# A change to a kernel

A Trainium2 kernel in raw Bass. Each change is traced through the code before it is run; then its result is given, and at the end why.

## The inputs

From the reference program:

~~~python
D_MODEL = 1024
BATCH = 1
SEQ = 1024
DEPTH = 1
DEC_BATCH = 1
DEC_SEQ = 64
PAST_LEN = 512
CHUNK = 64
RWKV_HEADS = 8
RWKV_HD = 64
RWKV_W = RWKV_HEADS * RWKV_HD
DECAY_LORA = 64
AAA_LORA = 64
GATE_LORA = 128
RWKV_SIZES = (RWKV_W, RWKV_W, RWKV_W, DECAY_LORA, AAA_LORA, GATE_LORA)
RWKV_COLS = 3 * RWKV_W + DECAY_LORA + AAA_LORA + GATE_LORA
GN_EPS = 64e-5
SWA_HEADS = 8
SWA_KV_HEADS = 2
SWA_GROUP = SWA_HEADS // SWA_KV_HEADS
SWA_HD = 64
WINDOW = 128
BAND_CHUNKS = WINDOW // CHUNK
MEM_TOKENS = 256
MEM_HEADS = 4
MEM_HD = 128
MEM_W = MEM_HEADS * MEM_HD
N_BRANCH = 3
BR_W = 512
IN_SIZES = (RWKV_COLS, SWA_HEADS * SWA_HD, SWA_KV_HEADS * SWA_HD, SWA_KV_HEADS * SWA_HD, MEM_W, N_BRANCH * D_MODEL)
IN_COLS = RWKV_COLS + SWA_HEADS * SWA_HD + 2 * SWA_KV_HEADS * SWA_HD + MEM_W + N_BRANCH * D_MODEL
D_FF = 2816
CONV_W = 3
RMS_EPS = 1e-6
kernel_name = 'hybrid_rwkv7_swa_sink_mem_convffn_step'
~~~

The reference program's inputs, by name, type and shape:

~~~text
x_prompt: float32 [1, 1024, 1024]
x_sample: float32 [1, 64, 1024]
cache_swa_k: float32 [1, 1, 128, 2, 64]
cache_swa_v: float32 [1, 1, 128, 2, 64]
cache_mem_k: float32 [1, 1, 256, 4, 128]
cache_mem_v: float32 [1, 1, 256, 4, 128]
state_rwkv: float32 [1, 1, 8, 64, 64]
state_shift: float32 [1, 1, 1, 1792]
state_conv: float32 [1, 1, 2, 2816]
mem_prompt: float32 [1, 256, 1024]
norm1_g: float32 [1, 1024]
w_in: float32 [1, 1024, 6144]
rwkv_mu: float32 [1, 1792]
rwkv_w0: float32 [1, 512]
rwkv_w2: float32 [1, 64, 512]
rwkv_a0: float32 [1, 512]
rwkv_a2: float32 [1, 64, 512]
rwkv_g2: float32 [1, 128, 512]
rwkv_kk: float32 [1, 512]
rwkv_ka: float32 [1, 512]
rwkv_rk: float32 [1, 8, 64]
rwkv_ln_g: float32 [1, 512]
rwkv_ln_b: float32 [1, 512]
swa_qn_g: float32 [1, 64]
swa_kn_g: float32 [1, 64]
swa_sink: float32 [1, 8]
mem_norm_g: float32 [1, 1024]
w_mem_kv: float32 [1, 1024, 1024]
mem_qn_g: float32 [1, 128]
mem_kn_g: float32 [1, 128]
w_branch: float32 [1, 3, 512, 1024]
w_out: float32 [1, 1024, 1024]
norm2_g: float32 [1, 1024]
w_up: float32 [1, 1024, 5632]
conv_w: float32 [1, 3, 2816]
conv_b: float32 [1, 2816]
w_down: float32 [1, 2816, 1024]
~~~

## The kernel

This version passes the check below. Parts that the changes do not touch are left out, as marked.

~~~python
from contextlib import ExitStack
import numpy as np
import concourse.bass as bass
from concourse import mybir
F32 = mybir.dt.float32
F32R = mybir.dt.float32r
ACT = mybir.ActivationFunctionType
ALU = mybir.AluOpType
AX = mybir.AxisListType
P = 128
D = 1024
DT = D // P
SEQ, DEC = 1024, 64
CHUNK = 64
WINDOW = 128
KEYS = WINDOW + CHUNK
FF = 2816
FT = FF // P
MEM = 256
R_TILES = 14
A_TILES = 10
GROUPS = ((0, 576), (576, 512))
PROMPT_END = SEQ - GROUPS[1][0]
# ... lines 24 to 45 left out
def cols(tensor, tiles, start, n):
    if isinstance(start, int):
        return tensor[:, tiles, start:start + n]
    return tensor[:, tiles, bass.ds(start, n)]
def copy(eng, dst, src):
    return eng.tensor_scalar(dst, src, 1.0, None, ALU.mult)
# ... lines 52 to 59 left out
        for sem in self.sems:
            self.nc.gpsimd.sem_clear(sem)
        return out
    def sb(self, name, shape, dtype=F32):
        return self.stack.enter_context(self.nc.sbuf_tensor(f"{self.tag}_{name}", shape, dtype))
    def ps(self, name, shape):
        return self.stack.enter_context(self.nc.psum_tensor(f"{self.tag}_{name}", shape, F32))
# ... lines 67 to 76 left out
def vec(c, name, i=0, n=1):
    a = VEC[name][0] + i
    return c.vecs[:, a:a + n]
# ... lines 80 to 82 left out
        sq, total = f.sb("sq", [P, DT, T]), f.sb("total", [P, T])
        xs, y, t = f.sb("xs", [P, T]), f.sb("y", [P, T]), f.sb("t", [P, T])
        xn = f.sb("xn", [P, 3, T])
        ps = f.ps("ps", [P, nb, 512])
# ... lines 87 to 138 left out
def dense_phase(nc, c, tag, T, steps, body, epilogue, slots=2, act_lag=1, store=None):
# ... lines 140 to 143 left out
    with Phase(nc, tag) as f:
# ... lines 145 to 218 left out
        def _(pe):
            def step(i, first):
                for b, (_, kt, x_hi, x_lo, begins, ends) in enumerate(body):
# ... lines 222 to 225 left out
                    for n in range(nb):
                        out = sums[:, a % 2, n, 0:nt]
                        for k in range(kt):
# ... lines 229 to 233 left out
                            mm = pe.matmul(out, wl, xh, start=False, stop=(ends and k == kt - 1))
# ... lines 235 to 250 left out
    body = [((w_at + s, w), DT, c.x_hi, c.x_lo, True, True) for s in range(2)]
    dense_phase(nc, c, tag, T, tiles // 2, body, epilogue)
def rsqrt_act(act, c, xs, t, y, root, r0, xs_ready, n0, scaled=False):
    act.wait_ge(xs_ready, n0)
    act.activation(t, xs, ACT.Ln, scale=LN_SCALE if scaled else 1.0).then_inc(root, 1)
    act.wait_ge(root, r0 + 1)
    act.activation(y, t, ACT.Exp, scale=-0.5,
                   **({"bias": vec(c, "log_half_scale")} if scaled else {})).then_inc(root, 1)
# ... lines 259 to 266 left out
def memory_phase(nc, c):
    with Phase(nc, "mem") as g:
        mem = g.sb("mem", [P, DT, MEM])
        m_hi, m_lo = g.sb("m_hi", [P, DT, MEM], F32R), g.sb("m_lo", [P, DT, MEM], F32R)
        mk = g.sb("mk", [P, 4, MEM])
# ... lines 272 to 283 left out
        body = [((s, c.a["w_mk"]), DT, m_hi, m_lo, True, True) for s in range(2)]
        dense_phase(nc, c, "mem2", MEM, 2, body, epilogue)
        with Phase(nc, "mem3") as f:
# ... lines 287 to 289 left out
            mv = f.sb("mv", [P, 2, 512])
            ps, pv = f.ps("ps", [P, 2, 512]), f.ps("pv", [P, 2, 512])
# ... lines 292 to 310 left out
            def _(pool):
                pool.wait_ge(hi_done, 1)
                pool.tensor_tensor(w_lo[:, :, :], raw[:, :, :], w_hi[:, :, :].bitcast(F32),
                                   ALU.subtract).then_inc(lo_done, 1)
            @block.tensor
            def _(pe):
                pe.wait_ge(squared, 1)
                for n in range(2):
                    mm = pe.matmul(ps[:, n, :], c.ones[:, :], sq[:, 2 * n:2 * n + 2, :].rearrange("p a t -> p (a t)"),
                                   start=True, stop=True)
                mm.then_inc(mean, 1)
                pe.wait_ge(lo_done, 1)
                for n in range(2):
                    tok = slice(n * P, (n + 1) * P)
                    for k in range(DT):
                        pe.matmul(pv[:, n, :], m_hi[:, k, tok], w_hi[:, k, :], start=(k == 0), stop=False)
                        pe.matmul(pv[:, n, :], m_hi[:, k, tok], w_lo[:, k, :], start=False, stop=False)
                        mm = pe.matmul(pv[:, n, :], m_lo[:, k, tok], w_hi[:, k, :], start=False, stop=(k == DT - 1))
                mm.then_inc(mv_sum, 1)
            @block.vector
            def _(dve):
                dve.wait_ge(mean, 1)
                dve.tensor_scalar(xs[:, :, :].rearrange("p (n a) t -> p n (a t)", n=2), ps[:, :, :], 1.0 / P, RMS_EPS,
                                  ALU.mult, ALU.add).then_inc(newton, 1)
                rsqrt_dve(dve, xs[:, :, :], t[:, :, :], y[:, :, :], root, 0, newton, 1)
                dve.scalar_tensor_tensor(mk[:, :, :], mk[:, :, :], vec(c, "mkn"), y[:, :, :], ALU.mult,
                                         ALU.mult).then_inc(newton, 1)
                dve.wait_ge(mv_sum, 1)
                dve.tensor_copy(mv[:, :, :], pv[:, :, :]).then_inc(mv_out, 1)
def attention_prep(nc, c, tag, g, T, pa, kw, vw):
# ... lines 341 to 343 left out
    prompt = T if g == 0 else PROMPT_END
    with Phase(nc, tag) as f:
        sq = f.sb("sq", [P, 2, T])
        xs, t, y = (f.sb(n, [P, n_n, T]) for n in ("xs", "t", "y"))
        ps = f.ps("ps", [P, 2, 2, 512])
        squared, ss, ss_read = f.sem("squared"), f.sem("ss"), f.sem("ss_read")
        root, newton, done, out, v_done, cache = (
            f.sem(n) for n in ("root", "newton", "done", "out", "v_done", "cache"))
        block = f.block()
        @block.sync
        def _(sp):
            if g == 1:
                w0 = WINDOW + PROMPT_END
                sp.dma_start(kw[:, w0:w0 + WINDOW], c.a["cache_k"]).then_inc(cache, 16)
                sp.dma_start(vw[:, w0:w0 + WINDOW], c.a["cache_v"]).then_inc(cache, 16)
# ... lines 359 to 361 left out
                for dst, src in (("o_kp", kw[:, PROMPT_END:PROMPT_END + WINDOW]),
                                 ("o_vp", vw[:, PROMPT_END:PROMPT_END + WINDOW]),
                                 ("o_ks", kw[:, w0 + CHUNK:w0 + KEYS]), ("o_vs", vw[:, w0 + CHUNK:w0 + KEYS])):
                    sp.dma_start(c.a[dst], src).then_inc(out, 16)
                sp.wait_ge(out, 64)
        @block.gpsimd
        def _(pool):
            pool.tensor_copy(vw[:, WINDOW:WINDOW + prompt], pa[:, 5, 0:prompt])
            if g == 0:
                pool.memset(kw[:, 0:WINDOW], 0.0)
                pool.memset(vw[:, 0:WINDOW], 0.0).then_inc(v_done, 1)
            else:
                pool.tensor_copy(vw[:, 2 * WINDOW + prompt:2 * WINDOW + T], pa[:, 5, prompt:T])
                pool.tensor_copy(kw[:, 0:WINDOW], c.kv_carry[:, 0])
                pool.tensor_copy(vw[:, 0:WINDOW], c.kv_carry[:, 1]).then_inc(v_done, 1)
        @block.scalar
        def _(act):
            for n, m in enumerate(normed_tiles):
                if n >= 2:
                    act.wait_ge(ss, n - 1)
                act.activation(sq[:, n % 2], pa[:, m], ACT.Square).then_inc(squared, 1)
            rsqrt_act(act, c, xs[:, :, :], t[:, :, :], y[:, :, :], root, 0, ss_read, n_n)
        @block.tensor
        def _(pe):
            for n, m in enumerate(normed_tiles):
                pe.wait_ge(squared, n + 1)
                if n >= 2:
                    pe.wait_ge(ss_read, n - 1)
                for b in range(nb):
                    mm = pe.matmul(ps[:, n % 2, b, 0:nt], (c.ones_head if m < 5 else c.ones)[:, :],
                                   sq[:, n % 2, b * nt:(b + 1) * nt], start=True, stop=True)
                mm.then_inc(ss, 1)
        @block.vector
        def _(dve):
            for n, m in enumerate(normed_tiles):
                dve.wait_ge(ss, n + 1)
                dve.tensor_scalar(two(xs[:, n], T), ps[:, n % 2, 0:nb, 0:nt], 1.0 / (64 if m < 5 else P), RMS_EPS,
                                  ALU.mult, ALU.add).then_inc(ss_read, 1)
            rsqrt_dve(dve, xs[:, :, :], t[:, :, :], y[:, :, :], root, 0, newton, 0)
            for n, m in enumerate(normed_tiles):
                gain = vec(c, "qn" if m < 4 else "kn" if m == 4 else "mqn")
                if m != 4:
                    dve.scalar_tensor_tensor(pa[:, m], pa[:, m], gain, y[:, n], ALU.mult, ALU.mult).then_inc(done, 1)
                    continue
                ins = dve.scalar_tensor_tensor(kw[:, WINDOW:WINDOW + prompt], pa[:, m, 0:prompt], gain,
                                               y[:, n, 0:prompt], ALU.mult, ALU.mult)
                if g == 1:
                    ins = dve.scalar_tensor_tensor(kw[:, 2 * WINDOW + prompt:2 * WINDOW + T], pa[:, m, prompt:T], gain,
                                                   y[:, n, prompt:T], ALU.mult, ALU.mult)
                ins.then_inc(done, 1)
            if g == 0:
                dve.wait_ge(done, n_n)
# ... lines 414 to 603 stand in the diff
X_R, X_K, X_V, X_B = slice(16, 20), slice(20, 24), slice(24, 28), slice(28, 32)
BD, BD_LOW, BD_LOW_T, BD_OFF_T, BD_UP, UP_INCL = range(6)
N_MASKS = 6
def rwkv_prep(nc, c, tag, g, T, ar):
    nb, nt = pieces(T)
    with Phase(nc, tag) as f:
        mask = f.sb("mask", [P, T])
        half = f.sb("half", [P, 8])
        one_ka = f.sb("one_ka", [P, 4])
        t1, t2, t3, sq = (f.sb(n, [P, 4, T]) for n in ("t1", "t2", "t3", "sq"))
        ps = f.ps("ps", [P, 2, 2, 512])
        setup, d_done, mixed, lora_in = f.sem("setup"), f.sem("d_done"), f.sem("mixed"), f.sem("lora_in")
        prod, tan, dstep, root, newton, a_free = (
            f.sem(n) for n in ("prod", "tan", "dstep", "root", "newton", "a_free"))
        out, g_done, sq_done = f.sem("out"), f.sem("g_done"), f.sem("sq_done")
        read = f.sem("read")
        block = f.block()
        pp = lambda n: ps[:, n % 2, 0:nb, 0:nt]
        raw = ar[:, RAW:RAW + 14, :]
        mix = ar[:, MIX:MIX + 14, :]
        @block.sync
        def _(sp):
            if g == 1:
                sp.wait_ge(d_done, 4)
                sp.dma_start(c.a["o_shp"], c.shift_out[:, 0]).then_inc(out, 16)
                sp.dma_start(c.a["o_shs"], c.shift_out[:, 1]).then_inc(out, 16)
                sp.wait_ge(out, 32)
        @block.gpsimd
        def _(pool):
            pool.memset(mask[:, :], 1.0).then_inc(setup, 1)
            pool.wait_ge(setup, 1)
            pool.memset(mask[:, :].rearrange("p (c t) -> p c t", t=CHUNK)[:, :, 0:1], 0.0).then_inc(setup, 1)
            pool.tensor_scalar(half[:, :], vec(c, "w0", 0, 8), 0.5, None, ALU.mult).then_inc(setup, 1)
            pool.tensor_scalar(one_ka[:, :], vec(c, "ka", 0, 4), -1.0, 1.0, ALU.mult, ALU.add).then_inc(setup, 1)
        @block.vector
        def _(dve):
            dve.tensor_tensor(mix[:, :, 1:T], raw[:, :, 0:T - 1], raw[:, :, 1:T], ALU.subtract).then_inc(d_done, 1)
# ... lines 641 to 643 left out
            else:
                dve.wait_ge(d_done, 1)
                dve.tensor_tensor(mix[:, :, 0], c.shift_carry[:, :], raw[:, :, 0], ALU.subtract).then_inc(d_done, 1)
                dve.tensor_tensor(mix[:, :, PROMPT_END], vec(c, "shift", 0, 14), raw[:, :, PROMPT_END],
                                  ALU.subtract).then_inc(d_done, 1)
                dve.tensor_copy(c.shift_out[:, 0], raw[:, :, PROMPT_END - 1])
                dve.tensor_copy(c.shift_out[:, 1], raw[:, :, T - 1]).then_inc(d_done, 1)
            dve.wait_ge(d_done, 3 if g == 0 else 4)
            for m in range(14):
                dve.scalar_tensor_tensor(mix[:, m], mix[:, m], vec(c, "mu", m), raw[:, m], ALU.mult,
                                         ALU.add).then_inc(mixed, 1)
            dve.wait_ge(mixed, 14)
            dve.wait_ge(tan, 2)
            dve.tensor_scalar(ar[:, X_XG], ar[:, X_XG], 0.5, 0.5, ALU.mult, ALU.add).then_inc(lora_in, 1)
            dve.wait_ge(tan, 2 + 4)
            dve.tensor_scalar(t1[:, :, :], t1[:, :, :], -0.5 * DECAY, -0.5 * DECAY, ALU.mult, ALU.add).then_inc(dstep, 1)
            dve.wait_ge(dstep, 1)
            dve.wait_ge(setup, 4)
            for m in range(4):
                dve.tensor_tensor_scan(ar[:, 4 + m], mask[:, :], t1[:, m], 0.0, ALU.mult, ALU.add)
            dve.wait_ge(tan, 2 + 8)
            dve.tensor_scalar(t2[:, :, :], t2[:, :, :], 0.5, 0.5, ALU.mult, ALU.add).then_inc(dstep, 1)
            for m in range(4):
                ins = dve.tensor_scalar(ar[:, 8 + m], ar[:, 20 + m], vec(c, "kk", m), None, ALU.mult)
            ins.then_inc(dstep, 1)
            dve.wait_ge(dstep, 3)
            for m in range(4):
                ins = dve.tensor_scalar(t3[:, m], t2[:, m], vec(c, "ka", m), one_ka[:, m:m + 1], ALU.mult, ALU.add)
            ins.then_inc(dstep, 1)
# ... lines 673 to 675 left out
            for m in range(4):
                ins = dve.scalar_tensor_tensor(t3[:, m], ar[:, 16 + m], vec(c, "rk", m), ar[:, 20 + m],
                                               ALU.mult, ALU.mult)
            ins.then_inc(dstep, 1)
            for m in range(4):
                dve.wait_ge(prod, 12 + m + 1)
                ins = dve.tensor_scalar(two(t1[:, m], T), pp(12 + m), 1e-24, None, ALU.max)
                ins.then_inc(read, 1)
# ... lines 684 to 692 left out
        def _(act):
# ... lines 694 to 696 left out
            act.activation(ar[:, X_XG], ar[:, X_XG], ACT.Tanh, scale=0.5).then_inc(tan, 1)
            act.wait_ge(setup, 4)
            for m in range(8):
                act.wait_ge(prod, m + 1)
                dst = t1 if m < 4 else t2
                act.activation(two(dst[:, m % 4], T), pp(m), ACT.Tanh, bias=half[:, m:m + 1], scale=0.5).then_inc(tan, 1)
            for m in range(4):
# ... lines 704 to 706 left out
                act.activation(two(ar[:, 12 + m], T), pp(8 + m), ACT.Copy).then_inc(g_done, 1)
# ... lines 708 to 711 left out
        def _(pe):
            def product(n, lhs, rhs, lo, hi):
                for b in range(nb):
                    mm = pe.matmul(ps[:, n % 2, b, 0:nt], lhs, rhs[lo:hi, b * nt:(b + 1) * nt], start=True, stop=True)
# ... lines 716 to 741 left out
def rwkv_scan(nc, c, tag, g, T, ar, o):
    n_chunks = T // CHUNK
    C = CHUNK
    with Phase(nc, tag) as f:
        two_of = lambda name, shape: [f.sb(f"{name}{u}", shape) for u in range(2)]
# ... lines 747 to 753 left out
        off_t, lk_bd, mb, mk = two_of("off_t", [P, 4, P]), two_of("lk_bd", [P, 4, P]), two_of("mb", [P, 4, C]), (
            two_of("mk", [P, 4, C]))
        x, sa, s0p = f.sb("x", [P, 4, P]), f.sb("sa", [P, 4, P]), f.sb("s0p", [P, 4, P])
        ps = [[f.ps(f"ps{u}{b}", [P, 4, P]) for b in range(3)] for u in range(2)]
# ... lines 758 to 762 left out
        S = {n: f.sem(n) for n in names}
        block = f.block()
        H = [slice(0, 64), slice(64, 128)]
# ... lines 766 to 773 left out
        def is_sample(n):
            return g == 1 and isinstance(n, int) and n == n_chunks - 1
# ... lines 776 to 779 left out
        def pairs(eng, body):
            n_loop = n_chunks // 2 - 1
            pair = lambda i: ((2 * i, 0, False), (2 * i + 1, 1, False))
            end = ((n_chunks - 1, 0, False),) if n_chunks % 2 else pair(n_chunks // 2 - 1)
            body(first_pair, pair(1))
            with eng.Fori(1, n_loop) as i:
                body(pair(i), pair(i + 1))
            if n_chunks % 2:
                body(pair(n_loop), end)
            body(end, ())
        @block.scalar
        def _(act):
            def decays(us):
                for n, u, early in us:
# ... lines 794 to 796 left out
                    for e in range(2):
                        src = ar[H[e], X_CUM, n * C:(n + 1) * C] if isinstance(n, int) else (
                            ar[H[e], X_CUM, bass.ds(n * C, C)])
                        ins = act.activation(en_bd[u][H[e], :, e * C:(e + 1) * C], src, ACT.Exp, scale=-1.0)
                    ins.then_inc(S["decays"], 1)
            def body(us, nxt):
                for n, u, early in us:
                    act.wait_ge(S["vtok"], n + 1)
                    act.activation(v_bd[u][:, :, :], ps_q[u][:, :, :], ACT.Copy).then_inc(S["vtok_read"], 1)
                for n, u, early in us:
                    act.wait_ge(S["pow2"], n + 1)
                    act.activation(m3[u][:, :, :], ps[u][0][:, :, :], ACT.Copy)
                    act.activation(m4[u][:, :, :], ps[u][1][:, :, :], ACT.Copy).then_inc(S["pow2_read"], 1)
                for n, u, early in us:
                    act.wait_ge(S["tok"], n + 1)
                    act.activation(b_bd[u][:, :, :], ps_q[0][:, :, :], ACT.Copy)
                    act.activation(k_bd[u][:, :, :], ps_q[1][:, :, :], ACT.Copy).then_inc(S["tok_read"], 1)
                for n, u, early in us:
                    act.wait_ge(S["pow4"], n + 1)
                    act.activation(m1[u][:, :, :], ps[u][0][:, :, :], ACT.Copy)
                    act.activation(m2[u][:, :, :], ps[u][1][:, :, :], ACT.Copy).then_inc(S["pow4_read"], 1)
                for n, u, early in us:
                    act.wait_ge(S["pow8"], n + 1)
                    act.activation(m3[u][:, :, :], ps[u][0][:, :, :], ACT.Copy).then_inc(S["pow8_read"], 1)
                for n, u, early in us:
                    act.wait_ge(S["dinv"], n + 1)
                    act.activation(m4[u][:, :, :], ps[u][0][:, :, :], ACT.Copy).then_inc(S["dinv_read"], 1)
                for n, u, early in us:
                    act.wait_ge(S["mprod"], n + 1)
                    act.activation(m1[u][:, :, :], ps[u][1][:, :, :], ACT.Copy).then_inc(S["m_read"], 1)
                decays(nxt)
                for n, u, early in us:
                    act.wait_ge(S["xs"], n + 1)
                    act.activation(x[:, :, :], ps_q[0][:, :, :], ACT.Copy).then_inc(S["xs_read"], 1)
                    act.wait_ge(S["sa"], n + 1)
                    act.activation(sa[:, :, :], ps_q[1][:, :, :], ACT.Copy).then_inc(S["sa_read"], 1)
                    act.wait_ge(S["osum"], n + 1)
                    act.activation(cols(o, slice(0, 4), n * C, C), ps[u][2][:, :, 0:C], ACT.Copy).then_inc(S["o_read"], 1)
# ... lines 835 to 852 left out
            def body(us, nxt):
                for n, u, early in us:
                    pool.wait_ge(S["at_read"], n + 1)
                    pool.tensor_tensor(y[u][:, :, :], m2[u][:, :, :], bc(c.ident[:, :]), ALU.add).then_inc(S["y1"], 1)
                for n, u, early in us:
                    pool.wait_ge(S["low"], n + 1)
                    pool.tensor_tensor(b_bd[u][:, :, :], b_bd[u][:, :, :], pc_of(u), ALU.mult)
                    pool.tensor_tensor(k_bd[u][:, :, :], k_bd[u][:, :, :], pc_of(u), ALU.mult).then_inc(S["hat"], 1)
                for n, u, early in us:
                    if not (early and n == 0):
                        pool.wait_ge(S["state"], n)
                    pool.tensor_tensor(s0p[:, :, :], state_in(n, u)[:, :, :], pc_of(u), ALU.mult).then_inc(S["s0p"], 1)
                    blocks(nxt[u:u + 1])
# ... lines 866 to 882 left out
            def body(us, nxt):
                for n, u, early in us:
                    dve.wait_ge(S["gram"], n + 1)
                    lt = spread(ps[u][1][:, :, 0:C])
                    dve.tensor_tensor(wide(m2[u]), lt, spread_mask(BD_LOW_T), ALU.mult).then_inc(S["at_read"], 1)
                    dve.tensor_tensor(wide(off_t[u]), lt, spread_mask(BD_OFF_T), ALU.mult)
                    dve.tensor_tensor(mb[u][:, :, :], ps[u][1][:, :, C:2 * C], bc(c.masks[:, UP_INCL, 0:C]), ALU.mult)
                    dve.tensor_tensor(wide(lk_bd[u]), spread(ps[u][2][:, :, 0:C]), spread_mask(BD_UP), ALU.mult)
                    dve.tensor_tensor(mk[u][:, :, :], ps[u][2][:, :, C:2 * C], bc(c.masks[:, UP_INCL, 0:C]),
                                      ALU.mult).then_inc(S["mk_read"], 1)
                    dve.wait_ge(S["low"], n + 1)
                    dve.tensor_tensor(m1[u][:, :, :], ps[u][0][:, :, :], mask(BD_LOW), ALU.mult).then_inc(S["low_read"], 1)
                for n, u, early in us:
                    dve.wait_ge(S["pow4"], n + 1)
                    dve.tensor_tensor(y[u][:, :, :], ps[u][2][:, :, :], y[u][:, :, :], ALU.add).then_inc(S["y2_read"], 1)
                for n, u, early in us:
                    dve.wait_ge(S["pow8"], n + 1)
                    dve.wait_ge(S["y2_read"], n + 1)
                    dve.tensor_tensor(y[u][:, :, :], ps[u][1][:, :, :], y[u][:, :, :], ALU.add).then_inc(S["y4_read"], 1)
                for n, u, early in us:
                    dve.wait_ge(S["y8"], n + 1)
                    dve.wait_ge(S["y4_read"], n + 1)
                    dve.tensor_tensor(y[u][:, :, :], ps[u][2][:, :, :], y[u][:, :, :], ALU.add).then_inc(S["y8_read"], 1)
                for n, u, early in us:
                    dve.wait_ge(S["t1"], n + 1)
                    dve.wait_ge(S["y8_read"], n + 1)
                    dve.tensor_tensor(m2[u][:, :, :], ps[u][2][:, :, :], y[u][:, :, :], ALU.add).then_inc(S["t1_read"], 1)
                for n, u, early in us:
                    dve.wait_ge(S["t2"], n + 1)
                    dve.tensor_tensor(m3[u][:, :, :], ps[u][0][:, :, :], y[u][:, :, :], ALU.add).then_inc(S["t2_read"], 1)
                for n, u, early in us:
                    dve.wait_ge(S["t3"], n + 1)
                    dve.tensor_tensor(m2[u][:, :, :], ps[u][1][:, :, :], y[u][:, :, :], ALU.add).then_inc(S["t3_read"], 1)
                for n, u, early in us:
                    dve.wait_ge(S["ssum"], n + 1)
                    dve.wait_ge(S["s0p"], n + 1)
                    dve.tensor_tensor(state_out(u)[:, :, :], ps_q[0][:, :, :], s0p[:, :, :],
                                      ALU.add).then_inc(S["state"], 1)
                    operands(nxt[u:u + 1])
# ... lines 922 to 1013 left out
        ps = f.ps("ps", [P, 2, 2, 512])
        mean, centred, squared, var, root, newton, done = (
            f.sem(n) for n in ("mean", "centred", "squared", "var", "root", "newton", "done"))
        read = f.sem("read")
# ... lines 1018 to 1112 left out
    body = []
# ... lines 1114 to 1116 left out
    dense_phase(nc, c, tag, T, DT, body, epilogue, slots=3, act_lag=2)
def add_phase(nc, c, tag, T, steps, body, base, load=None, store=None):
# ... lines 1119 to 1134 left out
    dense_phase(nc, c, tag, T, steps, body, epilogue, store=store_step if store is not None else None)
# ... lines 1136 to 1201 left out
    body = [((s, c.a["w_up"]), DT, c.x_hi, c.x_lo, True, True) for s in range(2)]
    dense_phase(nc, c, tag, T, FT, body, epilogue, act_lag=2)
# ... lines 1204 to 1210 left out
        c.ident, c.ones, c.ones_head = k.sb("ident", [P, P]), k.sb("ones", [P, P]), k.sb("ones_head", [P, P])
        c.lora = k.sb("lora", [P, 2, 512])
        c.masks = k.sb("masks", [P, N_MASKS, P])
# ... lines 1214 to 1271 left out
                pa = ka.sb("pa", [P, A_TILES, T])
                width = WINDOW + T if g == 0 else 2 * WINDOW + T
                kw, vw = ka.sb("kw", [P, width]), ka.sb("vw", [P, width])
# ... lines 1275 to 1306 left out
    ident = np.eye(P, dtype=np.float32)
# ... lines 1308 to 1310 left out
    masks = np.zeros((P, N_MASKS, P), np.float32)
# ... lines 1312 to 1319 left out
    alibi = np.zeros((P, 3, 4, KEYS), np.float32)
# ... lines 1321 to 1344 left out
    sink = np.asarray(x["swa_sink"][0])
# ... lines 1346 to 1408 left out
~~~

## The check

Each version is built for the chip and then run in the instruction-level simulator with its race detector on. The run must end, and the outputs must be finite and agree with the reference within bounds. A version can fail by a data race, a semaphore race, a deadlock, NaN or inf, wrong values, a read of memory that it has not written, or a refusal by the build. The simulator fills memory that was never written with NaN and refuses most reads of bytes that still belong to an earlier tile.

## Change 1, to the kernel above

~~~diff
--- before.py
+++ after.py
@@ -414,190 +414,280 @@
                 dve.wait_ge(v_done, 1)
                 dve.tensor_copy(c.kv_carry[:, 0], kw[:, T:T + WINDOW])
                 dve.tensor_copy(c.kv_carry[:, 1], vw[:, T:T + WINDOW])
+def wait_past(eng, sem, value):
+    if not (isinstance(value, int) and value <= 0):
+        eng.wait_ge(sem, value)
 def attention_phase(nc, c, tag, g, T, pa, kw, vw, o):
     n_chunks = T // CHUNK
+    C = CHUNK
+    w0 = WINDOW + PROMPT_END
     with Phase(nc, tag) as f:
         alibi = f.sb("alibi", [P, 3, 4, KEYS])
         mk, mv = f.sb("mk", [P, 2, 4, MEM]), f.sb("mv", [P, 2, 2, 512])
-        q, qm = f.sb("q", [P, 4, CHUNK]), f.sb("qm", [P, 4, CHUNK])
-        kwin, vwin = f.sb("kwin", [P, KEYS]), f.sb("vwin", [P, KEYS])
-        s, p = f.sb("s", [P, 4, KEYS]), f.sb("p", [P, 4, KEYS])
-        pm = f.sb("pm", [P, 2, MEM])
-        top, neg, srow, total, inv = (f.sb(n, [P, 4]) for n in ("top", "neg", "srow", "total", "inv"))
-        esink = f.sb("esink", [P, 4])
-        mtop, mneg, mtotal, minv = (f.sb(n, [P, 2]) for n in ("mtop", "mneg", "mtotal", "minv"))
-        vt = f.sb("vt", [P, 2, P])
-        pt, pt_tail, pmt = f.sb("pt", [P, 4, P]), f.sb("pt_tail", [CHUNK, 4, P]), f.sb("pmt", [P, 4, P])
-        ps_s, ps_m = f.ps("ps_s", [P, 2, 512]), f.ps("ps_m", [P, 2, MEM])
-        ps_v = f.ps("ps_v", [P, 4, P])
-        ps_t, ps_tail, ps_mt = f.ps("ps_t", [P, 4, P]), f.ps("ps_tail", [P, 4, P]), f.ps("ps_mt", [P, 4, P])
-        ps_o = f.ps("ps_o", [P, 8, CHUNK])
-        names = ("consts staged swa_scores mem_scores v_turned v_read biased topped shifted sink_exp exps summed "
-                 "inverse scaled turned pt_read tail_read mem_top mem_neg mem_exps mem_inv mem_scaled mem_turned "
-                 "pmt_read pv mem_pv swa_out mem_out").split()
+        two_of = lambda name, shape: [f.sb(f"{name}{u}", shape) for u in range(2)]
+        q_bd, s, p = two_of("q_bd", [P, 4, P]), two_of("s", [P, 4, KEYS]), two_of("p", [P, 4, KEYS])
+        top, neg, srow, total, esink, inv = (
+            two_of(n, [P, 4]) for n in ("top", "neg", "srow", "total", "esink", "inv"))
+        diag, pt, pt_tail = two_of("diag", [P, 4, P]), two_of("pt", [P, 4, P]), two_of("pt_tail", [P, 4, P])
+        qm, pm, mdiag, pmt = f.sb("qm", [P, 4, P]), f.sb("pm", [P, 4, MEM]), f.sb("mdiag", [P, 4, P]), f.sb("pmt", [P, 8, P])
+        mtop, mneg, mtotal, minv = (f.sb(n, [P, 4]) for n in ("mtop", "mneg", "mtotal", "minv"))
+        v_in = f.sb("v_in", [P, P])
+        v_before, v_now = f.sb("v_before", [P, P]), f.sb("v_now", [P, P])
+        v_cache, v_sample = f.sb("v_cache", [P, P]), f.sb("v_sample", [P, P])
+        ps_s, ps_m = f.ps("ps_s", [P, 2, 512]), f.ps("ps_m", [P, 4, MEM])
+        ps_t, ps_tail = f.ps("ps_t", [P, 4, P]), f.ps("ps_tail", [P, 4, P])
+        ps_o, ps_v = f.ps("ps_o", [P, 4, P]), f.ps("ps_v", [P, 4, P])
+        names = ("consts q_staged m_staged v_staged scores biased topped sunk shifted exps summed inverse scaled "
+                 "turned pt_read tail_read pv v_turned v_moved v_read swa_out mem_scores mem_top mem_shifted mem_exps "
+                 "mem_inverse mem_scaled mem_turned pmt_read mem_pv mem_out").split()
         S = {n: f.sem(n) for n in names}
         block = f.block()
-        def plan(c_):
-            if g == 1 and c_ == n_chunks - 1:
-                return WINDOW + PROMPT_END, 2, 1
-            return CHUNK * c_, (c_ if g == 0 and c_ < 2 else 2), 0
-        def chunks(eng, body):
-            peeled = 2 if g == 0 else 1
-            last = n_chunks if g == 0 else n_chunks - 1
-            for i in range(peeled):
-                body(i, i == 0, *plan(i))
-            with eng.Fori(peeled, last) as i:
-                body(i, False, i * CHUNK, 2, 0)
-            if g == 1:
-                body(last, False, *plan(last))
+        H = [slice(0, 64), slice(64, 128)]
+        def is_sample(n):
+            return g == 1 and isinstance(n, int) and n == n_chunks - 1
+        def pair(i):
+            return i, ((2 * i, 0), (2 * i + 1, 1))
+        def pairs(eng, first, body):
+            n_loop = n_chunks // 2 - 1
+            end = (n_chunks // 2, ((n_chunks - 1, 0),)) if n_chunks % 2 else pair(n_chunks // 2 - 1)
+            first(pair(0))
+            body(pair(0), pair(1))
+            with eng.Fori(1, n_loop) as i:
+                body(pair(i), pair(i + 1))
+            if n_chunks % 2:
+                body(pair(n_loop), end)
+            body(end, None)
+        def window(tensor, n):
+            start = w0 if is_sample(n) else n * C
+            return tensor[:, start:start + KEYS] if isinstance(start, int) else tensor[:, bass.ds(start, KEYS)]
         @block.sync
         def _(sp):
-            sp.dma_start(alibi[:, :, :, :], c.a["alibi"]).then_inc(S["consts"], 16)
-            sp.dma_start(mk[:, 0], c.a["o_mk"]).then_inc(S["consts"], 16)
-            sp.dma_start(mv[:, 0], c.a["o_mv"]).then_inc(S["consts"], 16)
-            sp.dma_start(mk[:, 1], c.a["cache_mk"]).then_inc(S["consts"], 16)
-            sp.dma_start(mv[:, 1], c.a["cache_mv"]).then_inc(S["consts"], 16)
+            for dst, src in ((alibi[:, :, :, :], "alibi"), (mk[:, 0], "o_mk"), (mv[:, 0], "o_mv"),
+                             (mk[:, 1], "cache_mk"), (mv[:, 1], "cache_mv")):
+                sp.dma_start(dst, c.a[src]).then_inc(S["consts"], 16)
             sp.wait_ge(S["consts"], 80)
         @block.gpsimd
         def _(pool):
-            def chunk(i, first, win, bias, mem):
-                if not first:
-                    pool.wait_ge(S["swa_scores"], i)
-                    pool.wait_ge(S["mem_scores"], i)
-                    pool.wait_ge(S["v_turned"], i)
-                pool.tensor_copy(q[:, :, :], cols(pa, slice(0, 4), i * CHUNK, CHUNK))
-                pool.tensor_copy(kwin[:, :], kw[:, win:win + KEYS] if isinstance(win, int) else kw[:, bass.ds(win, KEYS)])
-                pool.tensor_copy(vwin[:, :], vw[:, win:win + KEYS] if isinstance(win, int) else vw[:, bass.ds(win, KEYS)])
-                pool.tensor_copy(qm[:, :, :], cols(pa, slice(6, 10), i * CHUNK, CHUNK)).then_inc(S["staged"], 1)
-            chunks(pool, chunk)
+            def stage(m, chunks):
+                nq = C * len(chunks)
+                for n, u in chunks:
+                    wait_past(pool, S["scores"], n - 1)
+                    pool.tensor_tensor(q_bd[u][:, :, :].rearrange("p j (e t) -> p j e t", e=2),
+                                       cols(pa, slice(0, 4), n * C, C).unsqueeze(2).to_broadcast([P, 4, 2, C]),
+                                       c.masks[:, BD].rearrange("p (e t) -> p e t", e=2).unsqueeze(1).to_broadcast(
+                                           [P, 4, 2, C]), ALU.mult).then_inc(S["q_staged"], 1)
+                n0 = chunks[0][0]
+                wait_past(pool, S["v_turned"], m)
+                start = WINDOW + n0 * C
+                nv = C if is_sample(chunks[-1][0]) else nq
+                pool.tensor_copy(v_in[:, 0:nv], vw[:, start:start + nv] if isinstance(start, int) else (
+                    vw[:, bass.ds(start, nv)])).then_inc(S["v_staged"], 1)
+                wait_past(pool, S["mem_scores"], m)
+                pool.tensor_copy(qm[:, :, 0:nq], cols(pa, slice(6, 10), n0 * C, nq)).then_inc(S["m_staged"], 1)
+            pairs(pool, lambda now: stage(*now), lambda now, then: then and stage(*then))
         @block.tensor
         def _(pe):
-            pe.wait_ge(S["consts"], 80)
-            def chunk(i, first, win, bias, mem):
-                pe.wait_ge(S["staged"], i + 1)
-                if not first:
-                    pe.wait_ge(S["biased"], i)
-                    pe.wait_ge(S["v_read"], i)
-                pe.transpose(ps_v[:, 0, :], vwin[:, 0:P], c.ident[:, :])
-                pe.matmul(ps_v[0:CHUNK, 1, :], vwin[:, P:KEYS], c.ident[:, :],
-                          start=True, stop=True).then_inc(S["v_turned"], 1)
+            def scores(n, u):
+                pe.wait_ge(S["q_staged"], n + 1)
+                wait_past(pe, S["biased"], n)
+                keys = window(kw, n)
                 for j in range(4):
+                    mm = pe.matmul(ps_s[:, j // 2, (j % 2) * KEYS:(j % 2 + 1) * KEYS], q_bd[u][:, j, :], keys,
+                                   start=True, stop=True)
+                mm.then_inc(S["scores"], 1)
+            def mem_scores(m, chunks):
+                pe.wait_ge(S["m_staged"], m + 1)
+                wait_past(pe, S["pmt_read"], m)
+                nq = C * len(chunks)
+                for h in range(4):
+                    if is_sample(chunks[-1][0]):
+                        for u in range(2):
+                            mm = pe.matmul(ps_m[H[u], h, :], qm[:, h, H[u]], mk[:, u, h, :], start=True, stop=True)
+                    else:
+                        mm = pe.matmul(ps_m[0:nq, h, :], qm[:, h, 0:nq], mk[:, 0, h, :], start=True, stop=True)
+                mm.then_inc(S["mem_scores"], 1)
+            def turn_values(m, chunks):
+                pe.wait_ge(S["v_staged"], m + 1)
+                wait_past(pe, S["v_read"], m)
+                wait_past(pe, S["mem_out"], m - 1)
+                nv = C if is_sample(chunks[-1][0]) else C * len(chunks)
+                mm = pe.matmul(ps_v[0:nv, 0, :], v_in[:, 0:nv], c.ident[:, :], start=True, stop=True)
+                if isinstance(m, int) and m == 0:
+                    mm = pe.matmul(ps_v[:, 1, :], vw[:, 0:WINDOW], c.ident[:, :], start=True, stop=True)
+                if is_sample(chunks[-1][0]):
+                    pe.matmul(ps_v[:, 1, :], vw[:, w0 + C:w0 + KEYS], c.ident[:, :], start=True, stop=True)
+                    mm = pe.matmul(ps_v[H[1], 2, :], vw[:, w0:w0 + C], c.ident[:, :], start=True, stop=True)
+                mm.then_inc(S["v_turned"], 1)
+            def first(now):
+                pe.wait_ge(S["consts"], 80)
+                m, chunks = now
+                for n, u in chunks:
+                    scores(n, u)
+                turn_values(m, chunks)
+                mem_scores(m, chunks)
+            def body(now, then):
+                m, chunks = now
+                nq = C * len(chunks)
+                for n, u in chunks:
+                    if then and u < len(then[1]):
+                        scores(*then[1][u])
+                    if then and u == 0:
+                        turn_values(*then)
+                    pe.wait_ge(S["scaled"], n + 1)
+                    wait_past(pe, S["pt_read"], n)
+                    wait_past(pe, S["tail_read"], n)
+                    main, tail = (slice(0, P), slice(P, KEYS)) if u == 0 else (slice(C, KEYS), slice(0, C))
+                    for j in range(4):
+                        pe.matmul(ps_t[:, j, :], p[u][:, j, main], diag[u][:, j, :], start=True, stop=True)
+                    for j in range(4):
+                        mm = pe.matmul(ps_tail[H[u], j, :], p[u][:, j, tail], diag[u][:, j, :], start=True, stop=True)
+                    mm.then_inc(S["turned"], 1)
+                    pe.wait_ge(S["v_read"], m + 1)
+                    pe.wait_ge(S["tail_read"], n + 1)
+                    pe.wait_ge(S["pt_read"], n + 1)
+                    if u == 0:
+                        wait_past(pe, S["swa_out"], m)
+                    before, own = (v_cache, v_sample) if is_sample(n) else (v_before, v_now)
+                    v_main, v_tail = (before, own) if u == 0 else (own, before)
                     for e in range(2):
-                        h = slice(64 * e, 64 * e + 64)
-                        mm = pe.matmul(ps_s[h, j // 2, (j % 2) * KEYS:(j % 2 + 1) * KEYS], q[h, j, :], kwin[h, :],
-                                       start=True, stop=True)
-                mm.then_inc(S["swa_scores"], 1)
-                if not first:
-                    pe.wait_ge(S["mem_exps"], i)
+                        out = ps_o[H[e], :, u * C:(u + 1) * C]
+                        pe.matmul(out, v_main[:, H[e]], pt[u][:, :, H[e]], start=True, stop=False)
+                        mm = pe.matmul(out, v_tail[H[u], H[e]], pt_tail[u][H[u], :, H[e]], start=False, stop=True)
+                    mm.then_inc(S["pv"], 1)
+                pe.wait_ge(S["mem_scaled"], m + 1)
+                turned = ps_m[:, :, :].rearrange("p h (a k) -> p (h a) k", a=2)
                 for h in range(4):
-                    mm = pe.matmul(ps_m[64 * (h % 2):64 * (h % 2) + 64, h // 2, :], qm[:, h, :], mk[:, mem, h, :],
-                                   start=True, stop=True)
-                mm.then_inc(S["mem_scores"], 1)
-                pe.wait_ge(S["scaled"], i + 1)
-                if not first:
-                    pe.wait_ge(S["pt_read"], i)
-                    pe.wait_ge(S["tail_read"], i)
-                for j in range(4):
-                    pe.transpose(ps_t[:, j, :], p[:, j, 0:P], c.ident[:, :])
-                for j in range(4):
-                    mm = pe.matmul(ps_tail[0:CHUNK, j, :], p[:, j, P:KEYS], c.ident[:, :], start=True, stop=True)
-                mm.then_inc(S["turned"], 1)
-                pe.wait_ge(S["mem_scaled"], i + 1)
-                if not first:
-                    pe.wait_ge(S["pmt_read"], i)
-                for a in range(4):
-                    mm = pe.transpose(ps_mt[:, a, :], pm[:, a // 2, (a % 2) * P:(a % 2 + 1) * P], c.ident[:, :])
+                    for half in range(2):
+                        mm = pe.matmul(turned[:, 2 * h + half, 0:nq], pm[0:nq, h, half * P:(half + 1) * P],
+                                       mdiag[0:nq, h, 0:nq], start=True, stop=True)
                 mm.then_inc(S["mem_turned"], 1)
-                pe.wait_ge(S["v_read"], i + 1)
-                pe.wait_ge(S["pt_read"], i + 1)
-                pe.wait_ge(S["tail_read"], i + 1)
-                if not first:
-                    pe.wait_ge(S["swa_out"], i)
-                    pe.wait_ge(S["mem_out"], i)
-                for e in range(2):
-                    h = slice(64 * e, 64 * e + 64)
-                    pe.matmul(ps_o[h, 0:4, :], vt[:, 0, h], pt[:, :, h], start=True, stop=False)
-                    mm = pe.matmul(ps_o[h, 0:4, :], vt[0:CHUNK, 1, h], pt_tail[:, :, h], start=False, stop=True)
-                mm.then_inc(S["pv"], 1)
-                pe.wait_ge(S["pmt_read"], i + 1)
+                if then:
+                    mem_scores(*then)
+                pe.wait_ge(S["pmt_read"], m + 1)
+                pe.wait_ge(S["v_read"], m + (2 if then else 1))
+                wait_past(pe, S["mem_out"], m)
                 for h in range(4):
-                    q_ = slice(64 * (h % 2), 64 * (h % 2) + 64)
-                    for half in range(2):
-                        mm = pe.matmul(ps_o[:, 4 + h, :], mv[:, mem, half, h * P:(h + 1) * P],
-                                       pmt[:, 2 * (h // 2) + half, q_], start=(half == 0), stop=(half == 1))
+                    for u, q_ in enumerate(H if is_sample(chunks[-1][0]) else [slice(0, nq)]):
+                        for half in range(2):
+                            mm = pe.matmul(ps_v[:, h, q_], mv[:, u, half, h * P:(h + 1) * P],
+                                           pmt[:, 2 * h + half, q_], start=(half == 0), stop=(half == 1))
                 mm.then_inc(S["mem_pv"], 1)
-            chunks(pe, chunk)
+            pairs(pe, first, body)
         @block.vector
         def _(dve):
-            dve.wait_ge(S["consts"], 80)
-            def chunk(i, first, win, bias, mem):
-                dve.wait_ge(S["swa_scores"], i + 1)
+            def bias_and_top(n, u):
+                bias = n if g == 0 and isinstance(n, int) and n < 2 else 2
+                dve.wait_ge(S["scores"], n + 1)
+                wait_past(dve, S["exps"], n - 1)
                 for a in range(2):
                     ins = dve.scalar_tensor_tensor(
-                        s[:, 2 * a:2 * a + 2, :], ps_s[:, a, 0:2 * KEYS].rearrange("p (j k) -> p j k", j=2), 0.125,
+                        s[u][:, 2 * a:2 * a + 2, :], ps_s[:, a, 0:2 * KEYS].rearrange("p (j k) -> p j k", j=2), 0.125,
                         alibi[:, bias, 2 * a:2 * a + 2, :], ALU.mult, ALU.add)
                 ins.then_inc(S["biased"], 1)
-                dve.wait_ge(S["biased"], i + 1)
-                dve.tensor_reduce(top[:, :], s[:, :, :], AX.X, ALU.max).then_inc(S["topped"], 1)
-                dve.wait_ge(S["mem_scores"], i + 1)
-                dve.tensor_reduce(mtop[:, :], ps_m[:, :, :], AX.X, ALU.max).then_inc(S["mem_top"], 1)
-                dve.wait_ge(S["topped"], 3 * i + 1)
-                dve.tensor_tensor(top[:, :], top[:, :], vec(c, "sink", 0, 4), ALU.max).then_inc(S["topped"], 1)
-                dve.wait_ge(S["mem_top"], i + 1)
-                dve.tensor_scalar(mneg[:, :], mtop[:, :], -float(P) ** -0.5, None, ALU.mult).then_inc(S["mem_neg"], 1)
-                dve.wait_ge(S["topped"], 3 * i + 2)
-                dve.tensor_scalar(neg[:, :], top[:, :], -1.0, None, ALU.mult)
-                dve.tensor_tensor(srow[:, :], vec(c, "sink", 0, 4), top[:, :], ALU.subtract).then_inc(S["topped"], 1)
-                dve.wait_ge(S["v_turned"], i + 1)
-                if not first:
-                    dve.wait_ge(S["pv"], i)
-                dve.tensor_copy(vt[:, 0, :], ps_v[:, 0, :])
-                dve.tensor_copy(vt[0:CHUNK, 1, :], ps_v[0:CHUNK, 1, :]).then_inc(S["v_read"], 1)
-                dve.wait_ge(S["exps"], i + 1)
-                dve.tensor_tensor(total[:, :], total[:, :], esink[:, :], ALU.add).then_inc(S["summed"], 1)
-                dve.wait_ge(S["summed"], i + 1)
-                dve.reciprocal(inv[:, :], total[:, :]).then_inc(S["inverse"], 1)
-                dve.wait_ge(S["inverse"], i + 1)
-                dve.tensor_tensor(p[:, :, :], p[:, :, :], inv[:, :].unsqueeze(2).to_broadcast([P, 4, KEYS]),
-                                  ALU.mult).then_inc(S["scaled"], 1)
-                dve.wait_ge(S["mem_exps"], i + 1)
-                dve.reciprocal(minv[:, :], mtotal[:, :]).then_inc(S["mem_inv"], 1)
-                dve.wait_ge(S["mem_inv"], i + 1)
-                dve.tensor_tensor(pm[:, :, :], pm[:, :, :], minv[:, :].unsqueeze(2).to_broadcast([P, 2, MEM]),
-                                  ALU.mult).then_inc(S["mem_scaled"], 1)
-                dve.wait_ge(S["turned"], i + 1)
-                if not first:
-                    dve.wait_ge(S["pv"], i)
-                dve.tensor_copy(pt_tail[:, :, :], ps_tail[0:CHUNK, :, :]).then_inc(S["tail_read"], 1)
-                dve.wait_ge(S["mem_pv"], i + 1)
-                copy(dve, cols(o, slice(0, 4), i * CHUNK, CHUNK), ps_o[:, 0:4, :]).then_inc(S["swa_out"], 1)
-                copy(dve, cols(o, slice(4, 8), i * CHUNK, CHUNK), ps_o[:, 4:8, :]).then_inc(S["mem_out"], 1)
-            chunks(dve, chunk)
+                dve.wait_ge(S["biased"], n + 1)
+                dve.tensor_reduce(top[u][:, :], s[u][:, :, :], AX.X, ALU.max).then_inc(S["topped"], 1)
+                dve.wait_ge(S["topped"], n + 1)
+                dve.tensor_tensor(top[u][:, :], top[u][:, :], vec(c, "sink", 0, 4), ALU.max).then_inc(S["sunk"], 1)
+                dve.wait_ge(S["sunk"], n + 1)
+                dve.tensor_scalar(neg[u][:, :], top[u][:, :], -1.0, None, ALU.mult)
+                dve.tensor_tensor(srow[u][:, :], vec(c, "sink", 0, 4), top[u][:, :], ALU.subtract).then_inc(S["shifted"], 1)
+            def mem_top(m, chunks):
+                nq = C * len(chunks)
+                dve.wait_ge(S["mem_scores"], m + 1)
+                dve.tensor_reduce(mtop[0:nq, :], ps_m[0:nq, :, :], AX.X, ALU.max).then_inc(S["mem_top"], 1)
+                dve.wait_ge(S["mem_top"], m + 1)
+                wait_past(dve, S["mem_exps"], m)
+                dve.tensor_scalar(mneg[0:nq, :], mtop[0:nq, :], -float(P) ** -0.5, None,
+                                  ALU.mult).then_inc(S["mem_shifted"], 1)
+            def move_values(m, chunks):
+                dve.wait_ge(S["v_turned"], m + 1)
+                if isinstance(m, int) and m == 0:
+                    dve.tensor_copy(v_before[:, :], ps_v[:, 1, :])
+                else:
+                    dve.wait_ge(S["pv"], 2 * m)
+                    dve.tensor_copy(v_before[:, :], v_now[:, :]).then_inc(S["v_moved"], 1)
+                    dve.wait_ge(S["v_moved"], m)
+                if is_sample(chunks[-1][0]):
+                    dve.tensor_copy(v_sample[:, :], ps_v[:, 1, :])
+                    dve.tensor_copy(v_cache[H[1], :], ps_v[H[1], 2, :])
+                nv = C if is_sample(chunks[-1][0]) else C * len(chunks)
+                dve.tensor_copy(v_now[0:nv, :], ps_v[0:nv, 0, :]).then_inc(S["v_read"], 1)
+            def first(now):
+                dve.wait_ge(S["consts"], 80)
+                m, chunks = now
+                for n, u in chunks:
+                    bias_and_top(n, u)
+                move_values(m, chunks)
+                mem_top(m, chunks)
+            def body(now, then):
+                m, chunks = now
+                nq = C * len(chunks)
+                for n, u in chunks:
+                    dve.wait_ge(S["exps"], n + 1)
+                    dve.tensor_tensor(total[u][:, :], total[u][:, :], esink[u][:, :], ALU.add).then_inc(S["summed"], 1)
+                    dve.wait_ge(S["summed"], n + 1)
+                    dve.reciprocal(inv[u][:, :], total[u][:, :]).then_inc(S["inverse"], 1)
+                    dve.wait_ge(S["inverse"], n + 1)
+                    dve.tensor_tensor(diag[u][:, :, :], c.ident[:, :].unsqueeze(1).to_broadcast([P, 4, P]),
+                                      inv[u][:, :].unsqueeze(2).to_broadcast([P, 4, P]), ALU.mult).then_inc(S["scaled"], 1)
+                    if u == 0:
+                        dve.wait_ge(S["mem_exps"], m + 1)
+                        dve.reciprocal(minv[0:nq, :], mtotal[0:nq, :]).then_inc(S["mem_inverse"], 1)
+                        dve.wait_ge(S["mem_inverse"], m + 1)
+                        wait_past(dve, S["mem_turned"], m)
+                        dve.tensor_tensor(mdiag[0:nq, :, :], c.ident[0:nq, :].unsqueeze(1).to_broadcast([nq, 4, P]),
+                                          minv[0:nq, :].unsqueeze(2).to_broadcast([nq, 4, P]),
+                                          ALU.mult).then_inc(S["mem_scaled"], 1)
+                    if then and u < len(then[1]):
+                        bias_and_top(*then[1][u])
+                    dve.wait_ge(S["turned"], n + 1)
+                    dve.tensor_copy(pt_tail[u][H[u], :, :], ps_tail[H[u], :, :]).then_inc(S["tail_read"], 1)
+                if then:
+                    move_values(*then)
+                    mem_top(*then)
+                dve.wait_ge(S["pv"], chunks[-1][0] + 1)
+                copy(dve, cols(o, slice(0, 4), chunks[0][0] * C, nq), ps_o[:, :, 0:nq]).then_inc(S["swa_out"], 1)
+            pairs(dve, first, body)
         @block.scalar
         def _(act):
-            def chunk(i, first, win, bias, mem):
-                act.wait_ge(S["topped"], 3 * i + 3)
-                if not first:
-                    act.wait_ge(S["turned"], i)
+            def exps(n, u):
+                act.wait_ge(S["shifted"], n + 1)
+                wait_past(act, S["turned"], n - 1)
                 for j in range(4):
-                    act.activation(p[:, j, :], s[:, j, :], ACT.Exp, bias=neg[:, j:j + 1], accum_out=total[:, j:j + 1])
-                act.activation(esink[:, :], srow[:, :], ACT.Exp).then_inc(S["exps"], 1)
-                act.wait_ge(S["mem_neg"], i + 1)
-                if not first:
-                    act.wait_ge(S["mem_turned"], i)
-                for a in range(2):
-                    ins = act.activation(pm[:, a, :], ps_m[:, a, :], ACT.Exp, bias=mneg[:, a:a + 1],
-                                         scale=float(P) ** -0.5, accum_out=mtotal[:, a:a + 1])
+                    act.activation(p[u][:, j, :], s[u][:, j, :], ACT.Exp, bias=neg[u][:, j:j + 1],
+                                   accum_out=total[u][:, j:j + 1])
+                act.activation(esink[u][:, :], srow[u][:, :], ACT.Exp).then_inc(S["exps"], 1)
+            def mem_exps(m, chunks):
+                nq = C * len(chunks)
+                act.wait_ge(S["mem_shifted"], m + 1)
+                wait_past(act, S["mem_turned"], m)
+                for h in range(4):
+                    ins = act.activation(pm[0:nq, h, :], ps_m[0:nq, h, :], ACT.Exp, bias=mneg[0:nq, h:h + 1],
+                                         scale=float(P) ** -0.5, accum_out=mtotal[0:nq, h:h + 1])
                 ins.then_inc(S["mem_exps"], 1)
-                act.wait_ge(S["turned"], i + 1)
-                if not first:
-                    act.wait_ge(S["pv"], i)
-                act.activation(pt[:, :, :], ps_t[:, :, :], ACT.Copy).then_inc(S["pt_read"], 1)
-                act.wait_ge(S["mem_turned"], i + 1)
-                if not first:
-                    act.wait_ge(S["mem_pv"], i)
-                act.activation(pmt[:, :, :], ps_mt[:, :, :], ACT.Copy).then_inc(S["pmt_read"], 1)
-            chunks(act, chunk)
+            def first(now):
+                m, chunks = now
+                for n, u in chunks:
+                    exps(n, u)
+                mem_exps(m, chunks)
+            def body(now, then):
+                m, chunks = now
+                nq = C * len(chunks)
+                for n, u in chunks:
+                    act.wait_ge(S["turned"], n + 1)
+                    act.activation(pt[u][:, :, :], ps_t[:, :, :], ACT.Copy).then_inc(S["pt_read"], 1)
+                    if then and u < len(then[1]):
+                        exps(*then[1][u])
+                act.wait_ge(S["mem_turned"], m + 1)
+                wait_past(act, S["mem_pv"], m)
+                turned = ps_m[:, :, :].rearrange("p h (a k) -> p (h a) k", a=2)
+                act.activation(pmt[:, :, 0:nq], turned[:, :, 0:nq], ACT.Copy).then_inc(S["pmt_read"], 1)
+                if then:
+                    mem_exps(*then)
+                act.wait_ge(S["mem_pv"], m + 1)
+                act.activation(cols(o, slice(4, 8), chunks[0][0] * C, nq), ps_v[:, :, 0:nq],
+                               ACT.Copy).then_inc(S["mem_out"], 1)
+            pairs(act, first, body)
 RAW, MIX, EXTRA = 0, 14, 28
 X_BON, X_CUM, X_KK, X_G = slice(0, 4), slice(4, 8), slice(8, 12), slice(12, 16)
 X_WA, X_XG = 14, 15
~~~

### Trace

1. The diff, hunk by hunk.
 - `wait_past`: skips a wait whose value is an int that is at most 0.
 - Allocation: pairs `q_bd`, `s`, `p`, `diag`, `pt`, `pt_tail` and small columns; single `qm`, `pm`, `mdiag`, `pmt`, `v_in`, `v_before`, `v_now`, `v_cache`, `v_sample`. PSUM holds `ps_s`, `ps_m`, `ps_t`, `ps_tail`, `ps_o`, `ps_v`. The semaphore list is new.
 - `is_sample`, `pair`, `pairs`, `window`: replace `plan` and `chunks`.
 - gpsimd: `stage` writes `q_bd`, `v_in`, `qm`.
 - tensor: `scores`, `mem_scores`, `turn_values`, then turning and PV.
 - vector: `bias_and_top`, `mem_top`, `move_values`, normalising, output.
 - scalar: `exps`, `mem_exps`, PSUM reads, memory output.

2. Space and banks. `ps_s` takes 2 banks, `ps_m` (4×256×4 = 4096 bytes) 2, and the other four 1 each: 8 in all, the number the Trainium skill gives. Each matmul stays in one bank: two KEYS blocks are 384 fp32, and a `ps_m` row of 256 sits two to a bank. SBUF growth is about 20 KiB, and the outer total cannot be formed from the printed lines.

3. Operand legality. gpsimd reads only `pa`, `vw` and `c.masks`, so no PSUM. Row slices are `H[0]` and `H[1]`, starting at 0 and 64. `v_tail[H[u], H[e]]` and `pt_tail[u][H[u], :, H[e]]` share partitions. VectorE copies have one PSUM input. Nothing illegal appears; the builder's treatment of a register offset in a PE operand is not shown.

4. Prompt arithmetic. Do the two value tiles match the windows? For pair m, `v_now` is `vw[128+128m : 256+128m]` and `v_before` the 128 columns earlier. Chunk 2m has its window at 128m: the first 128 keys are `v_before`, the last 64 `v_now[H[0]]`. Chunk 2m+1 starts at 128m+64: keys 64 to 191 are `v_now`, keys 0 to 63 `v_before[H[1]]`. The `main`/`tail` slices say the same. Closed.

5. Loops for g=0. T=576, so `n_chunks`=9 and `n_loop`=3. The calls are `first(pair(0))`, `body(pair(0), pair(1))`, the loop i=1 and 2 giving (1,2) and (2,3), then `body(pair(3), end)` with end = (4, ((8,0),)), then `body(end, None)`. Every pair is prefetched once and consumed once. `Fori` excludes its upper bound: the removed code ran `Fori(peeled, last)` followed by `body(last, ...)`.

6. Ordering, first and middle trips.
 - `ps_s`: `scores(n)` waits `biased` n, hence VectorE's previous read is done.
 - `ps_m`: `mem_scores(then)` waits `pmt_read` m+1, after ScalarE's read of the turned data; the turn itself waits `mem_scaled`, which follows `mem_exps`.
 - `ps_t` and `ps_tail`: the PE waits `pt_read` n and `tail_read` n before writing.
 - `ps_o`: chunk u=0 waits `swa_out` m; VectorE reads only after `pv` of the pair's last chunk.
 - `ps_v`: `turn_values(m+1)` waits `v_read` m+1 and `mem_out` m; memory PV waits `v_read` m+2, after VectorE has moved the next values. No bank clash is found.

7. Is there a cycle around `pe.wait_ge(S["v_read"], m + (2 if then else 1))`? VectorE's `move_values(then)` waits `pv` at 2(m+1), issued by the PE earlier in the same body. `mem_scores(then)` waits `pmt_read` m+1, reached by ScalarE after `exps(then)`, which needs `shifted` from `bias_and_top(then)`; VectorE does that before its `turned` wait, and the PE issued those scores earlier. The cycle does not close.

8. Buffer reuse. `p[u]` waits `turned` n-1, covering chunk n-2. `q_bd[u]` waits `scores` n-1 likewise. `s[u]` waits `exps` n-1. `v_before` waits `pv` 2m, and `v_now` is overwritten only after `v_moved` m. At pair 1, `v_moved` is 1 and the wait is for 1. `pmt` waits `mem_pv` m. These hold.

9. Loops for g=1. T=512, `n_chunks`=8, `n_loop`=3, end=`pair(3)`=(3, ((6,0),(7,1))). Calls: `first(pair(0))`, `body(pair(0), pair(1))`, loop i=1 giving (1,2), loop i=2 giving (2,3), then `body(end, None)`. Pair 3 is therefore prefetched inside the loop, under the symbolic `pair(i + 1)`. Does the prefetch know that chunk 7 is the sample?

10. `is_sample` is `g == 1 and isinstance(n, int) and n == n_chunks - 1`. In the loop, n is `2 * (i + 1) + 1` on a loop variable, the same kind of value for which `window` and `cols` use `bass.ds`. The test is false when the code is emitted, so at i=2 all of pair 3's prefetch is of the prompt form.
 - `scores`: keys start at 7×64=448 instead of `w0`=576.
 - `mem_scores`: `mk[:, 0]` is used for all 128 rows, never `mk[:, 1]`.
 - `turn_values`: only `ps_v[:, 0]` is written; the two sample products are not emitted.
 - `move_values`: the branch writing `v_sample` and `v_cache` is not emitted.

11. Is there another place where the sample branch is emitted? `turn_values` and `move_values` are called from `first(pair(0))`, `body(pair(0), pair(1))`, the loop, and the odd-case `body(pair(n_loop), end)`. For g=1 the count is even, so that last call is absent, and the final call has `then` = None. Pairs 0 and 1 hold chunks 0 to 3. Hence no instruction writes `v_cache` or `v_sample` in this phase.

12. The consumer. In `body(end, None)`, n=7 is a plain int, so `before, own = (v_cache, v_sample) if is_sample(n) else (v_before, v_now)` picks the sample tiles. With u=1, `v_main` is `v_sample` and `v_tail` is `v_cache[H[1], ...]`. Both matmuls read SBUF that this phase never wrote: either NaN fill, or bytes left by an earlier tensor at that address. The waits before it are met: `v_read` reaches 4 through the prompt-form moves, and `scaled` and the reads arrive. The PE does reach the read.

13. Could the scan's pairing, which has the same `pairs` shape, excuse this? There, the printed prefetch `decays(nxt)` indexes chunks by position, while here the prefetched stage itself depends on the sample flag. It does not excuse it.

14. Ranking. The read of unwritten `v_sample`/`v_cache` is certain on every schedule and comes in the last body of the g=1 phase. Wrong scores and wrong memory keys for chunk 7 arise a little earlier but show only when outputs are compared. No race or deadlock was found to precede it. Should the bytes hold stale finite data that the simulator tolerated, wrong values would follow; NaN in the output is the other form. The forecast is a failure as a read of memory the kernel has not written.

Verdict before the run: it reads memory that it has not written, or goes out of bounds (chance of passing: 4 in 100).

### Result

The version read memory that it had not written, or went out of bounds.

~~~text
RuntimeError: Attempt to read data for sbuf tensor g1at_v_sample (id: 327) accessed memory that's potentially conflicting with
  - g1rs_y1 (line 64, 
~~~

## Trying a fix

Steps 9 to 12 found this fault: the loop prefetches pair 3 under a symbolic index, so chunk 7 is never seen as the sample. The message, printed cut, names `g1at_v_sample` (id 327) over bytes of `g1rs_y1`. A repair must make that prefetch a peeled call with plain ints.

~~~diff
--- before.py
+++ after.py
@@ -449,5 +449,5 @@
             return i, ((2 * i, 0), (2 * i + 1, 1))
         def pairs(eng, first, body):
-            n_loop = n_chunks // 2 - 1
+            n_loop = (n_chunks - 1) // 2 - 1
             end = (n_chunks // 2, ((n_chunks - 1, 0),)) if n_chunks % 2 else pair(n_chunks // 2 - 1)
             first(pair(0))
@@ -455,6 +455,5 @@
             with eng.Fori(1, n_loop) as i:
                 body(pair(i), pair(i + 1))
-            if n_chunks % 2:
-                body(pair(n_loop), end)
+            body(pair(n_loop), end)
             body(end, None)
         def window(tensor, n):
~~~

For 9 chunks `n_loop` stays 3. For 8 it becomes 2: the loop runs i=1, then `body(pair(2), end)` emits the sample scores, memory keys, value turns and moves with integer indices, so `v_sample` and `v_cache[H[1]]` are written before `v_read` reaches 4. Semaphore counts stay as they were. The new risks are a loop of one trip and sample code that has not run before; its slices and bank use look consistent, so a pass is likelier than not. Chance of passing: 83 in 100.

The patched version passed the check.

The pass bears out the peeled call. The patched version, not run on a chip, cures the fault: the sample form of the prefetch is now emitted, and the overlap between pairs is kept. No run tested either hunk alone. The cause's "never seen as the sample" is false: `body(end, None)` has n=7 as an int. Its "must" is too strong, since a fully unrolled loop would also give ints.

## Why change 1 failed

The rule comes from the code: a Python branch is decided when the code is emitted, so inside a `Fori` body whose loop variable is symbolic, as here, a test on `isinstance(n, int)` is false for every n formed from the loop variable. Before the change, `body(last, False, *plan(last))` after the loop did all of the sample chunk's work with an int. A chip would be harmed: by the code, chunk 7 would use stale values, the wrong key window and the wrong memory keys (not run).

The trace in hindsight. Steps 9 to 12 decided it, by the true cause. The message settles step 12's choice between NaN fill and leftover bytes: it names bytes of an earlier tensor.

Step 2 is false in "SBUF growth is about 20 KiB": by their shapes the removed buffers come to 19,072 bytes a partition and the new ones to 43,776, so growth is 24,704 bytes, about 24 KiB. The run reached the simulator, so space held.

Step 13 rested in part on left-out lines of the scan. The step 10 faults in scores and memory keys go with the same repair, and the patched version passed.

To carry over. When a software-pipelined loop prefetches the next item, check that an item special-cased by `isinstance(n, int)` is prefetched with an int as well as consumed with one, for both even and odd item counts.
